# A change to a kernel

A Trainium2 kernel in raw Bass for eight cores. Each change is traced through the code before it is run; then its result is given, and at the end why.

## The inputs

From the reference program:

~~~python
D_MODEL = 1024
BATCH = 1
SEQ = 2048
DEPTH = 1
N_MIXERS = 2
ATTN_HEADS = 16
ATTN_KV_HEADS = 2
ATTN_HEAD_DIM = 64
WINDOW = 128
BLOCK = 128
ATTN_QKV_WIDTH = (ATTN_HEADS + 2 * ATTN_KV_HEADS) * ATTN_HEAD_DIM
MLSTM_HEADS = 8
MLSTM_QK_DIM = 64
MLSTM_V_DIM = 128
CHUNK = 64
MLSTM_IN_WIDTH = MLSTM_HEADS * (2 * MLSTM_QK_DIM + 2 * MLSTM_V_DIM) + 2 * MLSTM_HEADS
D_FF = 2816
CONV_WIDTH = 3
PLE_DIM = 256
LN_EPS = 1e-5
ALPHA = (2.0 * DEPTH) ** 0.25
BETA = (8.0 * DEPTH) ** -0.25
kernel_name = "hybrid_swa_sink_mlstm_convffn_deepnorm"
N_ATTN_LAYERS = _n_layers_of(0)
N_MLSTM_LAYERS = _n_layers_of(1)
_drawn_inputs = setup_inputs
def setup_inputs(seed: int = 0) -> dict:
    key = jax.random.key(seed)
    ks = jax.random.split(key, 24)
    nrm = lambda k, shape: jax.random.normal(k, shape, jnp.float32)
    NA, NM = N_ATTN_LAYERS, N_MLSTM_LAYERS
    f_bias = jnp.broadcast_to(jnp.linspace(3.0, 6.0, MLSTM_HEADS, dtype=jnp.float32), (NM, MLSTM_HEADS))
    mlstm_b_gates = jnp.concatenate(
        [0.1 * nrm(ks[8], (NM, MLSTM_HEADS)), f_bias + 0.1 * nrm(ks[9], (NM, MLSTM_HEADS))], axis=-1)
    return {
        "x": nrm(ks[0], (BATCH, SEQ, D_MODEL)),
        "p": nrm(ks[1], (DEPTH, BATCH, SEQ, PLE_DIM)),
        "attn_w_qkv": nrm(ks[2], (NA, D_MODEL, ATTN_QKV_WIDTH)) * D_MODEL ** -0.5,
        "attn_b_qkv": 0.02 * nrm(ks[3], (NA, ATTN_QKV_WIDTH)),
        "attn_sinks": 0.5 * nrm(ks[4], (NA, ATTN_HEADS)),
        "attn_w_o": nrm(ks[5], (NA, ATTN_HEADS * ATTN_HEAD_DIM, D_MODEL)) * (ATTN_HEADS * ATTN_HEAD_DIM) ** -0.5 * BETA,
        "mlstm_w_in": nrm(ks[6], (NM, D_MODEL, MLSTM_IN_WIDTH)) * D_MODEL ** -0.5,
        "mlstm_b_gates": mlstm_b_gates,
        "mlstm_w_out": nrm(ks[7], (NM, MLSTM_HEADS * MLSTM_V_DIM, D_MODEL)) * (MLSTM_HEADS * MLSTM_V_DIM) ** -0.5 * BETA,
        "ln1_g": 1.0 + 0.02 * nrm(ks[10], (DEPTH, D_MODEL)),
        "ln1_b": 0.02 * nrm(ks[11], (DEPTH, D_MODEL)),
        "ffn_w_up": nrm(ks[12], (DEPTH, D_MODEL, 2 * D_FF)) * D_MODEL ** -0.5,
        "ffn_conv_w": nrm(ks[13], (DEPTH, CONV_WIDTH, 2 * D_FF)) * CONV_WIDTH ** -0.5,
        "ffn_conv_b": 0.02 * nrm(ks[14], (DEPTH, 2 * D_FF)),
        "ffn_w_down": nrm(ks[15], (DEPTH, D_FF, D_MODEL)) * D_FF ** -0.5 * BETA,
        "ple_w": nrm(ks[16], (DEPTH, PLE_DIM, D_MODEL)) * PLE_DIM ** -0.5,
        "ple_gate_w": nrm(ks[17], (DEPTH, D_MODEL, D_MODEL)) * D_MODEL ** -0.5,
        "ple_gate_b": 0.02 * nrm(ks[18], (DEPTH, D_MODEL)),
        "ln2_g": 1.0 + 0.02 * nrm(ks[19], (DEPTH, D_MODEL)),
        "ln2_b": 0.02 * nrm(ks[20], (DEPTH, D_MODEL)),
    }
def setup_inputs(seed=0):
    import zlib
    import numpy as np
    out = dict(_drawn_inputs(seed))
    spreads = {}
    factors = {'attn_b_qkv': 5.879,
     'attn_sinks': 5.822,
     'ln1_g': 2.987,
     'ln1_b': 2.894,
     'ffn_conv_b': 6.984,
     'ple_gate_b': 64.0,
     'ln2_g': 8.07,
     'ln2_b': 8.379}
    for name, (base, spread) in spreads.items():
        noise = np.random.default_rng([zlib.crc32(name.encode()), seed]).standard_normal(out[name].shape)
        drawn = base * np.exp(spread * noise) if base else spread * noise
        out[name] = __import__('jax').numpy.asarray(drawn.astype(out[name].dtype))
    for name, factor in factors.items():
        out[name] = (out[name] * factor).astype(out[name].dtype)
    return out
~~~

## The kernel

This version passes the check below. Parts that the changes do not touch are left out, as marked.

~~~python
from contextlib import ExitStack
import numpy as np
import concourse.bass as bass
from concourse import mybir
F32 = mybir.dt.float32
F32R = mybir.dt.float32r
ALU = mybir.AluOpType
ACT = mybir.ActivationFunctionType
P = 128
CORES = 8
SEQ, D = 2048, 1024
HEADS, KV, HD = 16, 2, 64
PAIRS = HEADS // KV
FF, PLE = 2816, 256
WINDOW, CONV = 128, 3
KT = D // P
NF = FF // P
HALF = 512
TOK = SEQ // CORES
TB = TOK // P
HALO = CONV - 1
NQ = HALO + TOK
NK = WINDOW + NQ
HK = HALO + P
HR = HALO * PAIRS
# ... lines 26 to 28 left out
SLOPES = [2.0 ** (-8.0 * (h + 1) / HEADS) for h in range(HEADS)]
ORDER = ([("k", 0), ("q", 0), ("v", 0)] + [("q", j) for j in range(1, PAIRS)] + [("p", 0)]
# ... lines 31 to 33 left out
UNIT = {name: u for u, name in enumerate(ORDER)}
EARLY = 3
# ... lines 36 to 43 left out
C_BK = C_BQ + PAIRS
C_BV = C_BK + 1
C_END = C_BV + 1
T_DIST = 0
T_QS = T_DIST + TB * 2 * P
T_REAL = T_QS + PAIRS
T_END = T_REAL + 1
# ... lines 51 to 55 left out
Z_PARTS = [(0, 4), (4, 6), (6, 7), (7, 8)]
ZN_PARTS = [(0, 1), (1, 4), (4, 7), (7, 8)]
# ... lines 58 to 63 left out
def build(nc, xT, pT_in, w_qkv, w_o, w_ple, w_gate, w_up, w_down, columns, tables, halo_tables, sinks,
# ... lines 65 to 68 left out
    with ExitStack() as ctx:
# ... lines 70 to 79 left out
        def new(name, shape, dt=F32):
            return nc.alloc_sbuf_tensor_at(name, shape, dt, offset=room(size(shape)))
        def share(*tensors):
            place = room(max(sum(size(s) for _, s, _ in ts) for ts in tensors))
            made = []
            for ts in tensors:
                o = place
                for name, shape, dt in ts:
                    made.append(nc.alloc_sbuf_tensor_at(name, shape, dt, offset=o))
                    o += size(shape)
            return made
        raw = [new(f"raw{i}", [P, 1024]) for i in range(RAW)]
        split = [[new(f"w{i}{part}", [P, 1024], F32R) for part in ("h", "l")] for i in range(SPLIT)]
        x_raw = new("x_raw", [P, KT, NK])
        xh, xl, x1h, x1l = share([("xh", [P, KT, NK], F32R), ("xl", [P, KT, NK], F32R)],
                                 [("x1h", [P, KT, NQ], F32R), ("x1l", [P, KT, NQ], F32R)])
        qh, ql, g2_b, b2_b, gelu0, gelu1, acth0, acth1, acth2, actl0, actl1, actl2, tap0, tap1 = share(
            [("qh", [P, PAIRS, NQ], F32R), ("ql", [P, PAIRS, NQ], F32R)],
            [("g2_b", [P, D], F32), ("b2_b", [P, D], F32)] + [(f"gelu{i}", [P, TOK], F32) for i in range(2)]
            + [(f"act{part}{i}", [P, TOK], F32R) for part in "hl" for i in range(ACTS)]
# ... lines 100 to 106 stand in the diff
        ks = [new(f"k{part}", [P, NK], F32R) for part in ("h", "l")]
# ... lines 108 to 114 stand in the diff
        g1_b, b1_b, gate_bb = new("g1_b", [P, D]), new("b1_b", [P, D]), new("gate_bb", [P, D])
        cols, table = new("cols", [P, C_END]), new("table", [P, T_END])
        hal = new("hal", [P, H_END])
# ... lines 118 to 124 stand in the diff
        hsink, hm, hbias, hsmx, hesink, hden, hrden = (
            new(n, [P, KV]) for n in ("hsink", "hm", "hbias", "hsmx", "hesink", "hden", "hrden"))
        hmean, hvar = new("hmean", [P, HALO]), new("hvar", [P, HALO])
        hz, hsq = new("hz", [P, KT, HALO]), new("hsq", [P, KT, HALO])
        mhalf = new("mhalf", [P, HALO])
        stats, mv = new("stats", [P, TB, KT, 6]), new("mv", [P, TB, 2])
        rstd, shift = new("rstd", [P, TB, 1]), new("shift", [P, TB, 1])
        bank = [ctx.enter_context(nc.psum_tensor(f"bank{i}", [P, HALF], F32)) for i in range(8)]
        def sem(name):
            return ctx.enter_context(nc.semaphore(name))
        raw_in = [sem(f"raw_in{i}") for i in range(RAW)]
        early_in = [[sem(f"early_in{u}{i}") for i in range(2)] for u in range(EARLY)]
        early_hi, early_lo = sem("early_hi"), [sem("early_lo0"), sem("early_lo1")]
        x_in = [sem(f"x_in{i}") for i in range(KT)]
        cols_in, table_in, sinks_in, hal_in, p_in = (sem("cols_in"), sem("table_in"), sem("sinks_in"), sem("hal_in"),
                                                 sem("p_in"))
        rows1_in, rows2_in = sem("rows1_in"), sem("rows2_in")
        w_hi, w_lo_gp, w_lo_ve, w_used = sem("w_hi"), sem("w_lo_gp"), sem("w_lo_ve"), sem("w_used")
        const_ok, ident_ok, ones_ok = sem("const_ok"), sem("ident_ok"), sem("ones_ok")
        x_hi, x_lo, p_hi, p_lo = sem("x_hi"), sem("x_lo"), sem("p_hi"), sem("p_lo")
# ... lines 145 to 153 stand in the diff
        ple_ps, ple_ok = sem("ple_ps"), sem("ple_ok")
        z_ok, z_turned, z_read, ln1_ok, zn_ve, zn_act = sem("z_ok"), sem("z_turned"), sem("z_read"), sem("ln1_ok"), sem("zn_ve"), \
            sem("zn_act")
        x1_turned, x1_sum, x1_hi, x1_lo = sem("x1_turned"), sem("x1_sum"), sem("x1_hi"), sem("x1_lo")
        ln1_var, ln1_rstd, ln2_var, ln2_rstd, hz_var, hz_rstd = (sem("ln1_var"), sem("ln1_rstd"), sem("ln2_var"),
                                                                 sem("ln2_rstd"), sem("hz_var"), sem("hz_rstd"))
        hz_ps, hz_sq, hz_sum, hz_hi, hz_lo = sem("hz_ps"), sem("hz_sq"), sem("hz_sum"), sem("hz_hi"), sem("hz_lo")
        gate_ps, gate_sum, gate_sig, resid, rows1_ok = (sem("gate_ps"), sem("gate_sum"), sem("gate_sig"), sem("resid"),
                                                        sem("rows1_ok"))
# ... lines 163 to 169 stand in the diff
        def z_rows(b, n, end=None):
            end = end or n + 1
            if n == KT - 1:
                return bank[B_O[0]][:, b * P:(b + 1) * P]
            return bank[rows_bank(b, n // 4)][:, n % 4 * P:(n % 4 + end - n) * P]
        def q_bank(j):
            return bank[B_Q[(j + 1) % 2]]
        def up_bank(kind, f):
            return bank[f % 2 * 2 + (kind == "uu")]
        def used(kind, i):
            return w_used, UNIT[kind, i] + 1
# ... lines 181 to 184 left out
        def f32(ap):
            return ap.bitcast(F32)
        block = ctx.enter_context(nc.Block())
        @block.sync
        def _(sp):
# ... lines 190 to 197 left out
            def load_early(u, i):
                kind, n = ORDER[u]
                sp.dma_start(raw[u][:, i * HALF:(i + 1) * HALF],
                             weights[kind](n)[:, i * HALF:(i + 1) * HALF]).then_inc(early_in[u][i], 16)
# ... lines 202 to 205 left out
            sp.dma_start(cols[:, :], columns[:, :]).then_inc(cols_in, 16)
            for i in range(2):
                load_early(1, i)
            sp.dma_start(table[:, :], tables[:, :]).then_inc(table_in, 16)
            for i in range(2):
                load_early(2, i)
            sp.dma_start(sink_b[:, :, :].rearrange("p a j -> p (a j)"), sinks[0, :].partition_broadcast(P)).then_inc(sinks_in, 16)
# ... lines 213 to 215 left out
            sp.dma_start(p_raw[:, :, :], pT_in[:, :, :]).then_inc(p_in, 16)
# ... lines 217 to 227 left out
            for b, half, done, count in ((1, 0, y_ve, 1), (1, 1, y_ve, 2), (0, 0, y_gp, 1), (0, 1, y_ve, 3)):
                sp.wait_ge(done, count)
                sp.dma_start(out[b, :, half * HALF:(half + 1) * HALF],
                             y[:, b, half * HALF:(half + 1) * HALF]).then_inc(stored, 16)
            sp.wait_ge(stored, 16 * 2 * TB)
        @block.tensor
        def _(pe):
# ... lines 235 to 238 left out
            def stationary(u, o, x, x_ready=None):
                if u >= EARLY:
                    pe.wait_ge(*low_done(u))
                w = split[u % SPLIT]
                for k in range(KT):
                    if u < EARLY and k % (KT // 2) == 0:
                        pe.wait_ge(early_lo[k * 2 // KT], u + 1)
                    if x_ready == x_lo:
                        pe.wait_ge(x_lo, k + 1)
                    if x_ready == o_lo and k == PAIRS - 1:
                        pe.wait_ge(o_lo, PAIRS)
                    last = mm3(o, [blocks(w[i])[:, k, :] for i in range(2)], [x[i](k) for i in range(2)],
                               k == 0, k == KT - 1)
                last.then_inc(w_used, 1)
            def tokens(x, first, n):
                return [lambda k, i=i: x[i][:, k, first:first + n] for i in range(2)]
            def project_q(j):
                if j == 1:
                    pe.wait_ge(k_lo, 1)
                if j >= 2:
                    pe.wait_ge(q_lo, j - 1)
                stationary(UNIT["q", j], q_bank(j)[:, 0:NQ], tokens(xs, NK - NQ, NQ))
            def scores(j):
                pe.wait_ge(q_lo, j + 1)
                pe.wait_ge(k_lo, 1)
                if j >= 1:
                    pe.wait_ge(logits_ok, TB * j)
                for b in range(TB):
                    for n, (a, e) in enumerate(((0, 0), (0, 1), (1, 0))):
                        for h in range(KV):
                            last = pe.matmul(bank[B_QK[h]][:, b * 2 * P:(b + 1) * 2 * P],
                                             qs[a][h * HD:(h + 1) * HD, j, HALO + b * P:HALO + (b + 1) * P],
                                             ks[e][h * HD:(h + 1) * HD, HALO + b * P:HALO + (b + 2) * P],
                                             start=n == 0, stop=n == 2, skip_group_check=True)
                last.then_inc(qk_ps, 1)
            def turn_v():
# ... lines 275 to 311 stand in the diff
                    for h in range(KV):
                        last = pe.matmul(bank[B_Q[h]][:, 0:HK],
                                         hqs[a][h * HD:(h + 1) * HD, :],
                                         ks[e][h * HD:(h + 1) * HD, 0:HK],
                                         start=n == 0, stop=n == 2, skip_group_check=True)
                last.then_inc(h_qk, 1)
            def halo_turn_prob():
                pe.wait_ge(h_exp, 1)
                for h in range(KV):
                    pe.transpose(bank[B_Q[0]][:, h * HR:(h + 1) * HR], hprob[0:HR, h, HALO:HK], ident[0:HR, 0:HR])
                for h in range(KV):
                    last = pe.transpose(bank[B_Q[0]][0:HALO, (KV + h) * HR:(KV + h + 1) * HR], hprob[0:HR, h, 0:HALO],
                                        ident[0:HR, 0:HR])
                last.then_inc(h_turned, 1)
            def halo_weigh_v():
                pe.wait_ge(h_probT, 1)
                for h in range(KV):
                    s = slice(h * HD, (h + 1) * HD)
                    pe.matmul(bank[B_Q[1]][0:HR, s], hprobT[:, h, :], v[:, 0, s], start=True, stop=False,
                              skip_group_check=True)
# ... lines 332 to 334 left out
            def halo_turn_o():
                pe.wait_ge(h_o, 1)
                pe.transpose(bank[B_Q[0]][:, 0:HR], ho[0:HR, :], ident[0:HR, 0:HR]).then_inc(h_oT, 1)
            def embed(i, b, k):
                u = UNIT["p", i]
                if (b, k) == (0, 0):
                    pe.wait_ge(*low_done(u))
                    pe.wait_ge(p_lo, 1)
                if k == 0 and i == 0:
                    pe.wait_ge(logits_ok, TB * PAIRS)
# ... lines 345 to 354 left out
            def project_o(n):
                if n == 0:
                    pe.wait_ge(h_lo, 1)
                    pe.wait_ge(o_lo, PAIRS - 1)
# ... lines 359 to 381 left out
            def halo_mean(src):
                pe.matmul(bank[B_HALO][:, 0:KT * HALO], ones[:, :], src, start=True, stop=True,
                          skip_group_check=True).then_inc(hz_ps, 1)
# ... lines 385 to 408 left out
            def down(f):
                pe.wait_ge(*low_done(UNIT["d", f]))
# ... lines 411 to 417 left out
            def down_last():
                for b in range(TB):
                    for half in range(2):
                        for f in (NF - 2, NF - 1):
                            if (b, half) == (0, 0):
                                pe.wait_ge(*low_done(UNIT["d", f]))
                                pe.wait_ge(act_lo, f + 1)
                            last = down_part(f, b, half)
                        last.then_inc(down_ps, 1)
            pe.wait_ge(ones_ok, 1)
# ... lines 428 to 459 stand in the diff
                    turn_z(n - 1)
            embed(1, 0, 0)
            turn_z(KT - 1)
            embed(1, 0, 1)
            for k in range(2):
                embed(1, 1, k)
            keep_warm(WARM_LN1)
            turn_x1(0)
            turn_x1(1)
# ... lines 469 to 487 left out
        def _(sc):
            def copy(o, i):
                return sc.activation(o, i, ACT.Copy)
            def high(kind, i):
                u = UNIT[kind, i]
                sc.wait_ge(raw_in[u % RAW], 16 * (u // RAW + (u % RAW >= EARLY)))
                if u >= SPLIT:
                    sc.wait_ge(w_used, u - SPLIT + 1)
                copy(split[u % SPLIT][0][:, :], raw[u % RAW][:, :]).then_inc(w_hi, 1)
            def x_high(k):
                sc.wait_ge(x_in[k], 16)
                copy(xh[:, k, :], x_raw[:, k, :]).then_inc(x_hi, 1)
            def q_high(j):
                sc.wait_ge(q_sum, j + 1)
                copy(qh[:, j, :], q_bank(j)[:, 0:NQ]).then_inc(q_hi, 1)
            def exps(j):
# ... lines 504 to 515 stand in the diff
                    sc.activation(hprob[0:HR, h, :], hprob[0:HR, h, :], ACT.Exp, scale=hal[0:HR, H_SLOPE + h:H_SLOPE + h + 1],
                                  bias=hbias[0:HR, h:h + 1], accum_out=hden[0:HR, h:h + 1])
                sc.activation(hesink[0:HR, :], hsmx[0:HR, :], ACT.Exp).then_inc(h_exp, 1)
            def prob_out(j):
# ... lines 520 to 529 stand in the diff
                else:
                    sc.wait_ge(*used("p", i))
                copy(ple[:, b, i * HALF:(i + 1) * HALF], bank[B_PLE[b]][:, :]).then_inc(ple_ok, 1)
            def high_early(u, i):
                sc.wait_ge(early_in[u][i], 16)
                s = slice(i * HALF, (i + 1) * HALF)
                copy(split[u][0][:, s], raw[u][:, s]).then_inc(early_hi, 1)
            sc.wait_ge(ones_ok, 1)
            sc.activation(hesink[0:HR, :], ones[0:HR, 0:KV], ACT.Exp)
            for k in range(KT):
                x_high(k)
                if k in (0, 3):
                    high_early(0, k // 3)
            high_early(1, 0)
            high_early(1, 1)
            sc.wait_ge(k_sum, 1)
            copy(ks[0][:, :], bank[B_Q[0]][:, 0:NK]).then_inc(k_hi, 1)
            high_early(2, 0)
# ... lines 548 to 583 stand in the diff
                high("o", n)
            high("p", 1)
            for k in range(3):
                high("g", k)
            for b in range(TB):
                ple_out(1, b)
            sc.wait_ge(ln1_ok, 1)
            def normalise_z(part):
                n, end = ZN_PARTS[part]
                if part == len(ZN_PARTS) - 1:
                    sc.wait_ge(zn_ve, part + 1)
                sc.activation(zn[:, 1, n * P:end * P], z_rows(1, n, end), ACT.Identity, scale=rstd[:, 1, :],
                              bias=shift[:, 1, :]).then_inc(zn_act, 1)
            normalise_z(0)
            normalise_z(1)
            for k in range(KT):
                sc.wait_ge(x1_sum, k + 1)
                copy(x1h[:, k, HALO:NQ], bank[B_X1[k % 2]][:, 0:TOK]).then_inc(x1_hi, 1)
# ... lines 602 to 605 left out
                if k == KT - 2:
                    sc.wait_ge(hz_sum, 1)
                    copy(x1h[:, :, 0:HALO], hz[:, :, :]).then_inc(hz_hi, 1)
# ... lines 609 to 617 left out
            def new_tap(kind, a, f, free, done):
# ... lines 619 to 622 left out
                sc.activation(tap[a][:, :], up_bank(kind, f)[:, HALO:NQ], ACT.Identity, scale=cols[:, c + 2:c + 3],
                              bias=cols[:, c + 3:c + 4]).then_inc(done, 1)
            for f in range(NF):
# ... lines 626 to 632 left out
                sc.activation(gelu[f % 2][:, :], up_bank("ug", f)[:, 0:TOK], ACT.Gelu_apprx_tanh).then_inc(gelu_ok, 1)
# ... lines 634 to 638 left out
                copy(acts[f % ACTS][0][:, :], up_bank("uu", f)[:, 0:TOK]).then_inc(act_hi, 1)
# ... lines 640 to 644 left out
            for half in range(2):
                s = slice(half * HALF, (half + 1) * HALF)
                sc.activation(y[:, 0, s], y[:, 0, s], ACT.Identity, scale=rstd[:, 0, :], bias=shift[:, 0, :]).then_inc(y_act, 1)
        @block.vector
        def _(ve):
            def own():
                ve.drain()
            def low(kind, i):
                u = UNIT[kind, i]
                w = split[u % SPLIT]
                ve.wait_ge(w_hi, u + 1 - EARLY)
                ve.tensor_tensor(w[1][:, :], raw[u % RAW][:, :], f32(w[0][:, :]), ALU.subtract).then_inc(w_lo_ve, 1)
            def low_early(u, i):
                s = slice(i * HALF, (i + 1) * HALF)
                ve.wait_ge(early_hi, 2 * u + i + 1)
                ve.tensor_tensor(split[u][1][:, s], raw[u][:, s], f32(split[u][0][:, s]), ALU.subtract).then_inc(early_lo[i], 1)
            def add_q(j):
                ve.wait_ge(*used("q", j))
                ve.tensor_scalar(q_bank(j)[:, 0:NQ], q_bank(j)[:, 0:NQ], table[:, T_QS + j:T_QS + j + 1],
                                 bqs[:, j:j + 1], ALU.mult, ALU.add).then_inc(q_sum, 1)
# ... lines 665 to 708 stand in the diff
                if k == 0:
                    low_early(0, 0)
            low_early(1, 0)
            ve.wait_ge(cols_in, 16)
            ve.wait_ge(*used("k", 0))
            ve.tensor_scalar(bank[B_Q[0]][:, 0:NK], bank[B_Q[0]][:, 0:NK], cols[:, C_BK:C_BK + 1], None,
                             ALU.add).then_inc(k_sum, 1)
            ve.wait_ge(table_in, 16)
            ve.tensor_tensor(bqs[:, :], cols[:, C_BQ:C_BQ + PAIRS], table[:, T_QS:T_QS + PAIRS], ALU.mult)
            ve.wait_ge(k_hi, 1)
            ve.tensor_tensor(ks[1][:, :], bank[B_Q[0]][:, 0:NK], f32(ks[0][:, :]), ALU.subtract).then_inc(k_lo, 1)
            low_early(2, 0)
            own()
            add_q(0)
            low_q(0)
            ve.wait_ge(sinks_in, 16)
            ve.wait_ge(hal_in, 16)
            ve.tensor_scalar(nsink_b[:, :, :], sink_b[:, :, :], -1.0, None, ALU.mult)
# ... lines 727 to 737 stand in the diff
                    ve.wait_ge(h_qk, 1)
                    for h in range(KV):
                        ve.tensor_tensor_reduce(hprob[0:HR, h, :], bank[B_Q[h]][0:HR, 0:HK], hal[0:HR, H_DIST:H_DIST + HK],
                                                1.0, hsink[0:HR, h:h + 1], ALU.add, ALU.max, hm[0:HR, h:h + 1])
                    own()
                    ve.scalar_tensor_tensor(hbias[0:HR, :], hm[0:HR, :], -1.0, hal[0:HR, H_SLOPE:H_SLOPE + KV],
                                            ALU.mult, ALU.mult)
# ... lines 745 to 753 stand in the diff
                    ve.wait_ge(hq_zero, 1)
                    own()
# ... lines 756 to 784 stand in the diff
                for b in range(TB):
                    for n in range(first, end):
                        last = ln_stats(b, n, z_rows(b, n))
                return last
            def ln_var(b, parts):
                return ve.bn_aggr(mv[:, b, :], stats[:, b, 0:parts, :])
            def ln_shift(b):
                return ve.scalar_tensor_tensor(shift[:, b, :], mv[:, b, 0:1], -1.0, rstd[:, b, :], ALU.mult, ALU.mult)
            for n in range(KT):
                if n in (KT - 2, KT - 1):
                    first, end = Z_PARTS[n - KT + 2]
                    ve.wait_ge(z_turned, end)
                    ln1_stats(first, end).then_inc(z_read, 1)
                ve.wait_ge(*used("o", n))
                ve.scalar_tensor_tensor(x_raw[:, n, NK - NQ:NK], x_raw[:, n, NK - NQ:NK], ALPHA, bank[B_O[n % 2]][:, 0:NQ],
                                        ALU.mult, ALU.add).then_inc(z_ok, 1)
                if n % 2 == 0 and n + 3 < KT:
                    low("o", n + 3)
                if n == 1:
                    ve.wait_ge(rows1_in, 16 * 3)
                    ve.tensor_scalar(g1_b[:, :], g1_b[:, :], ALPHA, None, ALU.mult)
                    ve.tensor_scalar(b1_b[:, :], b1_b[:, :], ALPHA, None, ALU.mult).then_inc(rows1_ok, 1)
                if n == 5:
                    low("g", 1)
            for n, end in Z_PARTS[2:]:
                ve.wait_ge(z_turned, end)
# ... lines 811 to 818 left out
            def normalise_z(part):
                n, end = ZN_PARTS[part]
                ve.tensor_scalar(zn[:, 0, n * P:end * P], z_rows(0, n, end), mv[:, 0, 0:1], rstd[:, 0, :],
                                 ALU.subtract, ALU.mult).then_inc(zn_ve, 1)
            normalise_z(0)
            normalise_z(1)
            def add_x1(k):
                ve.wait_ge(x1_turned, k + 1)
                ve.tensor_scalar(bank[B_X1[k % 2]][:, 0:TOK], bank[B_X1[k % 2]][:, 0:TOK], cols[:, C_G1 + k:C_G1 + k + 1],
                                 cols[:, C_B1 + k:C_B1 + k + 1], ALU.mult, ALU.add).then_inc(x1_sum, 1)
# ... lines 829 to 835 left out
            def low_x1(k):
                ve.wait_ge(x1_hi, k + 1)
                ve.tensor_tensor(x1l[:, k, HALO:NQ], bank[B_X1[k % 2]][:, 0:TOK], f32(x1h[:, k, HALO:NQ]),
                                 ALU.subtract).then_inc(x1_lo, 1)
            def halo_ln1(k):
                if k == 1:
# ... lines 842 to 846 left out
                    ve.tensor_tensor(hsq[:, :, :], hz[:, :, :], hz[:, :, :], ALU.mult).then_inc(hz_sq, 1)
# ... lines 848 to 850 left out
                if k == 4:
# ... lines 852 to 858 left out
                    ve.tensor_scalar(hz[:, :, :], hz[:, :, :], table[:, T_REAL:T_REAL + 1], None, ALU.mult).then_inc(hz_sum, 1)
# ... lines 860 to 873 left out
            ve.tensor_tensor(x1l[:, :, 0:HALO], hz[:, :, :], f32(x1h[:, :, 0:HALO]), ALU.subtract).then_inc(hz_lo, 1)
            low("ug", 0)
            for half in range(2):
                s = slice(half * HALF, (half + 1) * HALF)
                for b in range(TB):
# ... lines 879 to 882 left out
                    ve.tensor_tensor(gate[:, b, s], bank[rows_bank(b, half)][:, :], gate_bb[:, s], ALU.add).then_inc(gate_sum, 1)
# ... lines 884 to 899 left out
            for f in range(NF):
# ... lines 901 to 905 left out
                ve.tensor_tensor(conv_u, conv_u, gelu[f % 2][:, :], ALU.mult).then_inc(prod_ok, 1)
# ... lines 907 to 911 left out
                ve.tensor_tensor(acts[f % ACTS][1][:, :], conv_u, f32(acts[f % ACTS][0][:, :]), ALU.subtract).then_inc(act_lo, 1)
# ... lines 913 to 931 left out
            for half in range(2):
                s = slice(half * HALF, (half + 1) * HALF)
                ve.scalar_tensor_tensor(y[:, 1, s], y[:, 1, s], rstd[:, 1, :], b2_b[:, s], ALU.mult, ALU.add).then_inc(y_ve, 1)
# ... lines 935 to 937 left out
            ve.tensor_tensor(y[:, 0, HALF:], y[:, 0, HALF:], b2_b[:, HALF:], ALU.add).then_inc(y_ve, 1)
        @block.gpsimd
        def _(gp):
            gp.memset(ones[:, :], 1.0 / D).then_inc(ones_ok, 1)
            gp.memset(ident[:, :], 0.0).then_inc(const_ok, 1)
# ... lines 943 to 946 left out
            gp.wait_ge(const_ok, 1)
            gp.affine_select(out=ident[:, :], in_=ident[:, :], compare_op=ALU.not_equal, fill=1.0, base=0,
                             pattern=[[-1, P]], channel_multiplier=1).then_inc(ident_ok, 1)
            def lows(first, end):
                for u in range(first, end):
                    if not low_on_vector(u):
                        w = split[u % SPLIT]
                        gp.wait_ge(w_hi, u + 1 - EARLY)
                        gp.tensor_tensor(w[1][:, :], raw[u % RAW][:, :], f32(w[0][:, :]), ALU.subtract).then_inc(w_lo_gp, 1)
            def inverse_deviation(o, var):
                gp.tensor_scalar(o, var, EPS, None, ALU.add)
                gp.drain()
                return gp.tensor_tensor(o, o, mhalf[:, 0:o.shape[-1]], ALU.pow)
            for u in range(EARLY):
# ... lines 961 to 970 stand in the diff
            gp.wait_ge(hz_var, 1)
            inverse_deviation(hvar[:, :], hvar[:, :]).then_inc(hz_rstd, 1)
            gp.wait_ge(rows1_ok, 1)
            for b in range(TB):
                gp.wait_ge(zn_act if b else zn_ve, len(ZN_PARTS))
                gp.tensor_tensor(y[:, b, :], zn[:, b, :], g1_b[:, :], ALU.mult)
                gp.drain()
                gp.tensor_tensor(y[:, b, :], y[:, b, :], b1_b[:, :], ALU.add).then_inc(resid, 1)
            lows(UNIT["ug", 0], len(ORDER))
            gp.wait_ge(rows2_in, 16 * 2)
            for b in range(TB):
                gp.wait_ge(ln2_var, b + 1)
                inverse_deviation(rstd[:, b, :], mv[:, b, 1:2]).then_inc(ln2_rstd, 1)
            gp.wait_ge(y_act, 1)
            gp.tensor_tensor(y[:, 0, 0:HALF], y[:, 0, 0:HALF], g2_b[:, 0:HALF], ALU.mult)
            gp.drain()
            gp.tensor_tensor(y[:, 0, 0:HALF], y[:, 0, 0:HALF], b2_b[:, 0:HALF], ALU.add).then_inc(y_gp, 1)
def halo_and_tokens(a, core, before):
    first = core * TOK - before
# ... lines 990 to 993 left out
def shape_tables(core):
# ... lines 995 to 997 left out
    table = np.zeros((P, T_END), np.float32)
# ... lines 999 to 1016 left out
def kernel(**inputs):
# ... lines 1018 to 1029 left out
        bq.transpose(0, 2, 1).reshape(P, PAIRS), bkv.T], axis=1)
# ... lines 1031 to 1043 left out
    for core in range(CORES):
        table, halo = shape_tables(core)
# ... lines 1046 to 1057 left out
~~~

## The check

Each version is built for the chip and then run in the instruction-level simulator with its race detector on. The run must end, and the outputs must be finite and agree with the reference within bounds. A version can fail by a data race, a semaphore race, a deadlock, NaN or inf, wrong values, a read of memory that it has not written, or a refusal by the build. The simulator fills memory that was never written with NaN and refuses most reads of bytes that still belong to an earlier tile. The race detector takes semaphore waits and drains, with what follows from them, as order. Queue order serves between TensorE's matmuls and transposes, except in the row-tile case below; on another engine it does not order a compute instruction's write after an earlier compute instruction's read, whatever the distance. It also counts as data races, when nothing orders them, two engines on one PSUM bank and 32-partition quadrant, reads included; two matmuls from different row tiles of one tiling mode into one bank and quadrant; and two Pool instructions in which different Q7 cores both read or both write the same 16 partitions, the cores being counted from each operand's start partition. A wait on an engine's compute instruction covers its earlier compute instructions. Most reads of SBUF or PSUM bytes last written under another tensor's name are refused, padding included.

## Change 1, to the kernel above

~~~diff
--- before.py
+++ after.py
@@ -100,7 +100,7 @@
             + [(f"tap{i}", [P, TOK], F32) for i in range(2)])
         oh, ol, zn, gate = share([("oh", [P, PAIRS, NQ], F32R), ("ol", [P, PAIRS, NQ], F32R)],
                                  [("zn", [P, TB, D], F32), ("gate", [P, TB, D], F32)])
-        prob, probT, y = share([("prob", [P, TB, KV, 2 * P], F32), ("probT", [P, TB, 2, KV, P], F32)],
+        prob, probT, y = share([("prob", [P, 2, TB, KV, 2 * P], F32), ("probT", [P, 2 * TB, KV, P], F32)],
                                [("y", [P, TB, D], F32)])
         xs, x1s, qs, os_ = (xh, xl), (x1h, x1l), (qh, ql), (oh, ol)
         acts, gelu, tap = ((acth0, actl0), (acth1, actl1), (acth2, actl2)), (gelu0, gelu1), (tap0, tap1)
@@ -108,7 +108,6 @@
         v_tmp = new("v_tmp", [P, NK])
         v = new("v", [P, TB + 1, P])
         v_first = new("v_first", [P, P])
-        o_tok = new("o_tok", [P, TB, KV * HD])
         ple = new("ple", [P, TB, D])
         p_raw = new("p_raw", [P, 2, TOK])
         ps_ = [new(f"p{part}", [P, 2, TOK], F32R) for part in ("h", "l")]
@@ -118,7 +117,7 @@
         ident, ones = new("ident", [P, P]), new("ones", [P, P])
         sink_b, nsink_b = new("sink_b", [P, KV, PAIRS]), new("nsink_b", [P, KV, PAIRS])
         bqs = new("bqs", [P, PAIRS])
-        negm, smx, esink, den, rden = (new(n, [P, 2, TB, KV]) for n in ("negm", "smx", "esink", "den", "rden"))
+        negm, esink, den, rden = (new(n, [P, 2, TB, KV]) for n in ("negm", "esink", "den", "rden"))
         hprob, hprobT, hprobT_first = new("hprob", [P, KV, HK]), new("hprobT", [P, KV, HR]), new("hprobT_first", [P, KV, HR])
         hqs = [new(f"hq{part}", [P, P], F32R) for part in ("h", "l")]
         ho = new("ho", [P, KV * HD])
@@ -145,9 +144,10 @@
         k_sum, k_hi, k_lo = sem("k_sum"), sem("k_hi"), sem("k_lo")
         v_sum, v_turned, v_ok = sem("v_sum"), sem("v_turned"), sem("v_ok")
         q_sum, q_hi, q_lo = sem("q_sum"), sem("q_hi"), sem("q_lo")
-        qk_ps, logits_ok, sink_arg, exps_ok = sem("qk_ps"), sem("logits_ok"), sem("sink_arg"), sem("exps_ok")
+        qk_ps, logits_ok, exps_ok, rden_ok, scaled_ok = (sem("qk_ps"), sem("logits_ok"), sem("exps_ok"), sem("rden_ok"),
+                                                         sem("scaled_ok"))
         esink_ok, prob_turned, probT_ok = sem("esink_ok"), sem("prob_turned"), [sem("probT_ok0"), sem("probT_ok1")]
-        pv_ps, o_ok, o_turned, o_hi, o_lo = sem("pv_ps"), sem("o_ok"), sem("o_turned"), sem("o_hi"), sem("o_lo")
+        pv_ps, o_lo = sem("pv_ps"), sem("o_lo")
         hq_zero, hq_ok = sem("hq_zero"), sem("hq_ok")
         h_qk, h_max, h_exp, h_turned, h_probT = sem("h_qk"), sem("h_max"), sem("h_exp"), sem("h_turned"), sem("h_probT")
         h_pv, h_o, h_oT, h_hi, h_lo = sem("h_pv"), sem("h_o"), sem("h_oT"), sem("h_hi"), sem("h_lo")
@@ -163,7 +163,7 @@
         tapg_ok, tapu_ok, convg_ok, gelu_ok = sem("tapg_ok"), sem("tapu_ok"), sem("convg_ok"), sem("gelu_ok")
         prod_ok, act_hi, act_lo, down_ps = sem("prod_ok"), sem("act_hi"), sem("act_lo"), sem("down_ps")
         ln2_ok, y_act, y_ve, y_gp, stored = sem("ln2_ok"), sem("y_act"), sem("y_ve"), sem("y_gp"), sem("stored")
-        B_Q, B_QK, B_PT, B_PV, B_OT = (0, 1), (2, 3), (4, 5), 6, 7
+        B_Q, B_QK, B_PT, B_PV, B_V, B_VT = (0, 1), (2, 3), (4, 5), (6, 7), 6, 7
         B_O, B_X1, B_PLE, B_HALO = (0, 1), (1, 2), (2, 3), 3
         def rows_bank(b, half):
             return 4 + 2 * half + b
@@ -275,37 +275,30 @@
                 pe.wait_ge(v_sum, 1)
                 pe.wait_ge(ident_ok, 1)
                 for i in range(TB + 1):
-                    pe.transpose(bank[B_OT][:, i * P:(i + 1) * P], v_tmp[:, HALO + i * P:HALO + (i + 1) * P], ident[:, :])
-                pe.transpose(bank[B_OT][0:HALO, HALF - P:HALF], v_tmp[:, 0:HALO], ident[:, :]).then_inc(v_turned, 1)
+                    pe.transpose(bank[B_VT][:, i * P:(i + 1) * P], v_tmp[:, HALO + i * P:HALO + (i + 1) * P], ident[:, :])
+                pe.transpose(bank[B_VT][0:HALO, HALF - P:HALF], v_tmp[:, 0:HALO], ident[:, :]).then_inc(v_turned, 1)
             def turn_prob(j):
                 for b in range(TB):
-                    pe.wait_ge(exps_ok, j * TB + b + 1)
+                    pe.wait_ge(scaled_ok, j * TB + b + 1)
                     if j >= 1:
                         pe.wait_ge(probT_ok[b], j)
                     for kt in range(2):
                         for h in range(KV):
                             last = pe.transpose(bank[B_PT[b]][:, (2 * kt + h) * P:(2 * kt + h + 1) * P],
-                                                prob[:, b, h, kt * P:(kt + 1) * P], ident[:, :])
+                                                prob[:, j % 2, b, h, kt * P:(kt + 1) * P], ident[:, :])
                     last.then_inc(prob_turned, 1)
             def weigh_v(j):
                 pe.wait_ge(v_ok, 1)
-                if j >= 1:
-                    pe.wait_ge(o_ok, j)
+                if j >= 2:
+                    pe.wait_ge(o_lo, j - 1)
                 for b in range(TB):
                     pe.wait_ge(probT_ok[b], j + 1)
+                for t, first, end in ((1, 0, TOK), (0, 0, P), (2, P, TOK)):
+                    slots = slice(1, 3) if t == 1 else slice(t * 3 // 2, t * 3 // 2 + 1)
                     for h in range(KV):
-                        for kt in range(2):
-                            last = pe.matmul(bank[B_PV][:, (b * KV + h) * HD:(b * KV + h + 1) * HD],
-                                             probT[:, b, kt, h, :], v[:, b + kt, h * HD:(h + 1) * HD],
-                                             start=kt == 0, stop=kt == 1, skip_group_check=True)
+                        last = pe.matmul(bank[B_PV[j % 2]][h * HD:(h + 1) * HD, first:end], v[:, t, h * HD:(h + 1) * HD],
+                                         probT[:, slots, h, :], start=t == 1, stop=t == 2, skip_group_check=True)
                 last.then_inc(pv_ps, 1)
-            def turn_o(j):
-                pe.wait_ge(o_ok, j + 1)
-                if j >= 1:
-                    pe.wait_ge(o_lo, j)
-                for b in range(TB):
-                    last = pe.transpose(bank[B_OT][:, b * P:(b + 1) * P], o_tok[:, b, :], ident[:, :])
-                last.then_inc(o_turned, 1)
             def halo_scores():
                 pe.wait_ge(hq_ok, 1)
                 for n, (a, e) in enumerate(((0, 0), (0, 1), (1, 0))):
@@ -428,32 +421,30 @@
             keep_warm(WARM_START)
             stationary(UNIT["k", 0], bank[B_Q[0]][:, 0:NK], tokens(xs, 0, NK), x_lo)
             project_q(0)
-            stationary(UNIT["v", 0], bank[B_PV][:, 0:NK], tokens(xs, 0, NK))
+            stationary(UNIT["v", 0], bank[B_V][:, 0:NK], tokens(xs, 0, NK))
             for j in range(PAIRS - 1):
                 scores(j)
                 if j == 0:
                     turn_v()
+                project_q(j + 1)
                 if j >= 2:
-                    turn_o(j - 2)
-                project_q(j + 1)
+                    weigh_v(j - 2)
                 if j >= 1:
-                    weigh_v(j - 1)
-                turn_prob(j)
+                    turn_prob(j - 1)
             scores(PAIRS - 1)
             halo_scores()
-            turn_o(PAIRS - 3)
-            weigh_v(PAIRS - 2)
+            weigh_v(PAIRS - 3)
+            turn_prob(PAIRS - 2)
             for k in range(2):
                 embed(0, 0, k)
+            weigh_v(PAIRS - 2)
+            halo_turn_prob()
             turn_prob(PAIRS - 1)
-            halo_turn_prob()
-            turn_o(PAIRS - 2)
             halo_weigh_v()
-            weigh_v(PAIRS - 1)
             halo_turn_o()
             for k in range(2):
                 embed(0, 1, k)
-            turn_o(PAIRS - 1)
+            weigh_v(PAIRS - 1)
             for n in range(KT):
                 project_o(n)
                 if n >= 1:
@@ -504,12 +495,14 @@
                 for b in range(TB):
                     sc.wait_ge(logits_ok, j * TB + b + 1)
                     for h in range(KV):
-                        last = sc.activation(prob[:, b, h, :], prob[:, b, h, :], ACT.Exp, scale=-1.0,
+                        last = sc.activation(prob[:, j % 2, b, h, :], prob[:, j % 2, b, h, :], ACT.Exp, scale=-1.0,
                                              bias=negm[:, j % 2, b, h:h + 1], accum_out=den[:, j % 2, b, h:h + 1])
                     last.then_inc(exps_ok, 1)
             def exp_sink(j):
-                sc.wait_ge(sink_arg, j + 1)
-                sc.activation(esink[:, j % 2], smx[:, j % 2], ACT.Exp).then_inc(esink_ok, 1)
+                for h in range(KV):
+                    last = sc.activation(esink[:, j % 2, :, h:h + 1], negm[:, j % 2, :, h:h + 1], ACT.Exp,
+                                         bias=sink_b[:, h, j:j + 1])
+                last.then_inc(esink_ok, 1)
             def halo_exps():
                 sc.wait_ge(h_max, 1)
                 for h in range(KV):
@@ -520,10 +513,7 @@
                 sc.wait_ge(prob_turned, j * TB + 1)
                 if j >= 1:
                     sc.wait_ge(pv_ps, j)
-                copy(probT[:, 0].rearrange("p a h q -> p (a h q)"), bank[B_PT[0]][:, :]).then_inc(probT_ok[0], 1)
-            def o_high(j):
-                sc.wait_ge(o_turned, j + 1)
-                copy(oh[:, j, HALO:NQ], bank[B_OT][:, 0:TOK]).then_inc(o_hi, 1)
+                copy(probT[:, 0:2].rearrange("p a h q -> p (a h q)"), bank[B_PT[0]][:, :]).then_inc(probT_ok[0], 1)
             def ple_out(i, b):
                 if b == 0:
                     sc.wait_ge(ple_ps, i + 1)
@@ -548,36 +538,33 @@
             high_early(2, 1)
             q_high(0)
             high("q", 1)
+            high("q", 2)
             for j in range(PAIRS):
-                if j >= 1:
-                    prob_out(j - 1)
-                if j + 2 < PAIRS:
-                    high("q", j + 2)
-                elif j + 2 == PAIRS:
+                if j >= 2:
+                    prob_out(j - 2)
+                if j + 3 < PAIRS:
+                    high("q", j + 3)
+                elif j + 3 == PAIRS:
                     high("p", 0)
                 else:
-                    high("o", 0)
-                    high("o", 1)
+                    high("o", j + 2 - PAIRS)
                 if j == 0:
                     sc.wait_ge(v_turned, 1)
-                    copy(v[:, :, :].rearrange("p t d -> p (t d)"), bank[B_OT][:, 0:HALF - P])
-                    copy(v_first[0:HALO, :], bank[B_OT][0:HALO, HALF - P:HALF]).then_inc(v_ok, 1)
+                    copy(v[:, :, :].rearrange("p t d -> p (t d)"), bank[B_VT][:, 0:HALF - P])
+                    copy(v_first[0:HALO, :], bank[B_VT][0:HALO, HALF - P:HALF]).then_inc(v_ok, 1)
                 if j == 1:
                     sc.wait_ge(p_in, 16)
                     copy(ps_[0][:, :, :], p_raw[:, :, :]).then_inc(p_hi, 1)
                 exps(j)
-                if j >= 2:
-                    o_high(j - 2)
                 if j == PAIRS - 1:
                     halo_exps()
-                exp_sink(j)
                 if j + 1 < PAIRS:
                     q_high(j + 1)
+                exp_sink(j)
+            prob_out(PAIRS - 2)
             prob_out(PAIRS - 1)
-            o_high(PAIRS - 2)
             sc.wait_ge(h_oT, 1)
             copy(oh[:, :, 0:HALO], bank[B_Q[0]][:, 0:HR].rearrange("p (t j) -> p j t", t=HALO)).then_inc(h_hi, 1)
-            o_high(PAIRS - 1)
             for b in range(TB):
                 ple_out(0, b)
             for n in range(2, KT):
@@ -665,44 +652,34 @@
             def low_q(j):
                 ve.wait_ge(q_hi, j + 1)
                 ve.tensor_tensor(ql[:, j, :], q_bank(j)[:, 0:NQ], f32(qh[:, j, :]), ALU.subtract).then_inc(q_lo, 1)
-            def logits(j):
-                ve.wait_ge(qk_ps, j + 1)
-                if j >= 1:
-                    ve.wait_ge(prob_turned, TB * j)
-                for b in range(TB):
-                    for h in range(KV):
-                        last = ve.tensor_tensor_reduce(prob[:, b, h, :], bank[B_QK[h]][:, b * 2 * P:(b + 1) * 2 * P],
-                                                       table[:, T_DIST + b * 2 * P:T_DIST + (b + 1) * 2 * P],
-                                                       -SLOPES[h * PAIRS + j], nsink_b[:, h, j:j + 1],
-                                                       ALU.add, ALU.min, negm[:, j % 2, b, h:h + 1])
-                    last.then_inc(logits_ok, 1)
-                own()
-                ve.tensor_tensor(smx[:, j % 2], negm[:, j % 2],
-                                 sink_b[:, :, j].unsqueeze(1).to_broadcast([P, TB, KV]), ALU.add).then_inc(sink_arg, 1)
+            def logits(j, b):
+                if b == 0:
+                    ve.wait_ge(qk_ps, j + 1)
+                    if j >= 2:
+                        ve.wait_ge(prob_turned, TB * (j - 1))
+                for h in range(KV):
+                    last = ve.tensor_tensor_reduce(prob[:, j % 2, b, h, :], bank[B_QK[h]][:, b * 2 * P:(b + 1) * 2 * P],
+                                                   table[:, T_DIST + b * 2 * P:T_DIST + (b + 1) * 2 * P],
+                                                   -SLOPES[h * PAIRS + j], nsink_b[:, h, j:j + 1],
+                                                   ALU.add, ALU.min, negm[:, j % 2, b, h:h + 1])
+                last.then_inc(logits_ok, 1)
             def inverse(j):
                 ve.wait_ge(exps_ok, TB * (j + 1))
                 ve.wait_ge(esink_ok, j + 1)
                 ve.tensor_tensor(den[:, j % 2], den[:, j % 2], esink[:, j % 2], ALU.add)
                 own()
-                ve.reciprocal(rden[:, j % 2], den[:, j % 2])
-                own()
+                ve.reciprocal(rden[:, j % 2], den[:, j % 2]).then_inc(rden_ok, 1)
             def prob_out(j):
                 ve.wait_ge(prob_turned, j * TB + 2)
                 if j >= 1:
                     ve.wait_ge(pv_ps, j)
-                ve.tensor_copy(probT[:, 1].rearrange("p a h q -> p (a h q)"), bank[B_PT[1]][:, :]).then_inc(probT_ok[1], 1)
-            def normalise(j):
+                ve.tensor_copy(probT[:, 2:4].rearrange("p a h q -> p (a h q)"), bank[B_PT[1]][:, :]).then_inc(probT_ok[1], 1)
+            def out_o(j):
+                pv = bank[B_PV[j % 2]][:, 0:TOK]
                 ve.wait_ge(pv_ps, j + 1)
-                if j >= 1:
-                    ve.wait_ge(o_turned, j)
-                ve.tensor_tensor(o_tok[:, :, :].rearrange("p b (h d) -> p (b h) d", h=KV),
-                                 bank[B_PV][:, 0:TB * KV * HD].rearrange("p (c d) -> p c d", d=HD),
-                                 rden[:, j % 2].rearrange("p b h -> p (b h)").unsqueeze(2).to_broadcast([P, TB * KV, HD]),
-                                 ALU.mult).then_inc(o_ok, 1)
-            def low_o(j):
-                ve.wait_ge(o_hi, j + 1)
-                ve.tensor_tensor(ol[:, j, HALO:NQ], bank[B_OT][:, 0:TOK], f32(oh[:, j, HALO:NQ]),
-                                 ALU.subtract).then_inc(o_lo, 1)
+                ve.tensor_copy(oh[:, j, HALO:NQ], pv)
+                own()
+                ve.tensor_tensor(ol[:, j, HALO:NQ], pv, f32(oh[:, j, HALO:NQ]), ALU.subtract).then_inc(o_lo, 1)
             for k in range(KT):
                 ve.wait_ge(x_hi, k + 1)
                 ve.tensor_tensor(xl[:, k, :], x_raw[:, k, :], f32(xh[:, k, :]), ALU.subtract).then_inc(x_lo, 1)
@@ -727,11 +704,14 @@
             ve.tensor_tensor(hsink[0:HR, :], hal[0:HR, H_SINK:H_SINK + KV], hal[0:HR, H_INV:H_INV + KV], ALU.mult)
             own()
             ve.wait_ge(*used("v", 0))
-            ve.tensor_scalar(v_tmp[:, :], bank[B_PV][:, 0:NK], cols[:, C_BV:C_BV + 1], None, ALU.add).then_inc(v_sum, 1)
+            ve.tensor_scalar(v_tmp[:, :], bank[B_V][:, 0:NK], cols[:, C_BV:C_BV + 1], None, ALU.add).then_inc(v_sum, 1)
             for j in range(PAIRS):
+                if j >= 2:
+                    prob_out(j - 2)
+                logits(j, 0)
                 if j >= 1:
-                    prob_out(j - 1)
-                logits(j)
+                    inverse(j - 1)
+                logits(j, 1)
                 if j + 1 < PAIRS:
                     add_q(j + 1)
                 if j == PAIRS - 1:
@@ -745,9 +725,7 @@
                     own()
                     ve.tensor_tensor(hsmx[0:HR, :], hal[0:HR, H_SINK:H_SINK + KV], hbias[0:HR, :], ALU.add).then_inc(h_max, 1)
                 if j >= 2:
-                    low_o(j - 2)
-                if j >= 1:
-                    inverse(j - 1)
+                    out_o(j - 2)
                 if j + 1 < PAIRS:
                     low_q(j + 1)
                 if j + 1 == PAIRS - 1:
@@ -756,29 +734,28 @@
                     for i in range(2):
                         last = ve.tensor_copy(hqs[i][:, 0:HR].rearrange("d (t j) -> d j t", t=HALO), f32(qs[i][:, :, 0:HALO]))
                     last.then_inc(hq_ok, 1)
-                if j >= 1:
-                    normalise(j - 1)
+            prob_out(PAIRS - 2)
+            inverse(PAIRS - 1)
+            out_o(PAIRS - 2)
             ve.wait_ge(h_turned, 1)
             ve.tensor_copy(hprobT[:, :, :].rearrange("p h r -> p (h r)"), bank[B_Q[0]][:, 0:KV * HR])
             ve.tensor_copy(hprobT_first[0:HALO, :, :].rearrange("p h r -> p (h r)"),
                            bank[B_Q[0]][0:HALO, KV * HR:2 * KV * HR]).then_inc(h_probT, 1)
-            prob_out(PAIRS - 1)
-            low_o(PAIRS - 2)
             ve.wait_ge(h_exp, 1)
             ve.tensor_tensor(hden[0:HR, :], hden[0:HR, :], hesink[0:HR, :], ALU.add)
             own()
             ve.reciprocal(hrden[0:HR, :], hden[0:HR, :])
-            inverse(PAIRS - 1)
+            prob_out(PAIRS - 1)
+            own()
             ve.wait_ge(h_pv, 1)
             ve.tensor_tensor(ho[0:HR, :].rearrange("r (h d) -> r h d", h=KV),
                              bank[B_Q[1]][0:HR, 0:KV * HD].rearrange("r (h d) -> r h d", h=KV),
                              hrden[0:HR, :].unsqueeze(2).to_broadcast([HR, KV, HD]), ALU.mult).then_inc(h_o, 1)
-            normalise(PAIRS - 1)
             ve.wait_ge(h_hi, 1)
             ve.tensor_tensor(ol[:, :, 0:HALO], bank[B_Q[0]][:, 0:HR].rearrange("p (t j) -> p j t", t=HALO),
                              f32(oh[:, :, 0:HALO]), ALU.subtract).then_inc(h_lo, 1)
             low("o", 1)
-            low_o(PAIRS - 1)
+            out_o(PAIRS - 1)
             def ln_stats(b, part, src):
                 return ve.bn_stats(stats[:, b, part, :], src)
             def ln1_stats(first, end):
@@ -961,10 +938,26 @@
                 gp.wait_ge(early_hi, 2 * u + 2)
                 gp.tensor_tensor(split[u][1][:, HALF:], raw[u][:, HALF:], f32(split[u][0][:, HALF:]),
                                  ALU.subtract).then_inc(early_lo[1], 1)
-            lows(EARLY, UNIT["q", 3])
-            gp.wait_ge(p_hi, 1)
-            gp.tensor_tensor(ps_[1][:, :, :], p_raw[:, :, :], f32(ps_[0][:, :, :]), ALU.subtract).then_inc(p_lo, 1)
-            lows(UNIT["q", 3], UNIT["g", 3])
+            def scale(j):
+                gp.wait_ge(rden_ok, j + 1)
+                for b in range(TB):
+                    for h in range(KV):
+                        last = gp.tensor_scalar(prob[:, j % 2, b, h, :], prob[:, j % 2, b, h, :],
+                                                rden[:, j % 2, b, h:h + 1], 1.0, ALU.mult, ALU.mult)
+                    last.then_inc(scaled_ok, 1)
+            lows(EARLY, UNIT["q", 4])
+            for j in range(PAIRS):
+                scale(j)
+                if j + 4 < PAIRS:
+                    lows(UNIT["q", j + 4], UNIT["q", j + 4] + 1)
+                elif j + 4 == PAIRS:
+                    lows(UNIT["p", 0], UNIT["p", 0] + 1)
+                elif j + 3 == PAIRS:
+                    lows(UNIT["o", 0], UNIT["o", 0] + 1)
+                if j == 1:
+                    gp.wait_ge(p_hi, 1)
+                    gp.tensor_tensor(ps_[1][:, :, :], p_raw[:, :, :], f32(ps_[0][:, :, :]), ALU.subtract).then_inc(p_lo, 1)
+            lows(UNIT["o", 1], UNIT["g", 3])
             gp.wait_ge(ln1_var, 1)
             inverse_deviation(rstd[:, :, 0], mv[:, :, 1]).then_inc(ln1_rstd, 1)
             lows(UNIT["g", 3], UNIT["ug", 0])
~~~

### Trace

1. Hunks in order.
 - prob gains a j%2 axis, [P,2,TB,KV,2P]; probT becomes [P,2*TB,KV,P].
 - o_tok and smx are removed.
 - Semaphores sink_arg, o_ok, o_turned and o_hi go; rden_ok and scaled_ok come.
 - B_PV becomes banks (6,7), with B_V=6 and B_VT=7.
 - PE: turn_prob waits scaled_ok; weigh_v writes a transposed output on 64 partitions per head; turn_o is gone; the loop is reordered.
 - ACT: exps is indexed by j%2, exp_sink reads negm with bias sink_b, the weight highs run one unit earlier, prob_out runs two behind.
 - VE: logits is split by b, inverse increments rden_ok, out_o replaces normalise and low_o, some own() calls go.
 - Pool: scale(j) is interleaved with lows.

2. Space. prob is 8192 B and probT 4096 B, so the shared place grows from 8192 to 12288 B. o_tok frees 1024 B and smx 32 B, leaving about 3 KiB of growth. RAW and SPLIT are left out, so the total cannot be formed. y (8192 B) now lies over prob only, and is written by Pool after zn_ve or zn_act, long after the last transpose.

3. Does weigh_v pair the right blocks? turn_prob(b) puts kt,h at column (2kt+h)*P. `probT[:, 0:2]` takes b=0 and `probT[:, 2:4]` takes b=1, so slot = 2b+kt. The old product paired it with v[b+kt]: slots 0,1,2,3 with v tiles 0,1,1,2. In the new loop, t=1 takes slots 1:3 over columns 0:256; t=0 gives 0*3//2=0 over 0:128; t=2 gives 3 over 128:256. All four pairs match, and the columns are the query tokens.

4. Do the accumulation bits hold? t=1 comes first with start=True and covers 0:256, clearing the bank for the quadrants of its h and setting all the columns. t=0 and t=2 then add. h=0 writes quadrants 0-1, h=1 quadrants 2-3, so one start cannot clear the other (zero region in the Trainium skill's PSUM page). K is 128 in all six, so there are no differing row tiles. Output start partitions 0 and 64 are legal. The moving operand is [P,2,P] against [64,256]: 256 elements on each side. The Trainium skill does not say whether shapes must match in rank, which leaves some doubt.

5. Is the normalisation equal? prob has query rows on partitions, rden[:, j%2, b, h] is per query, and scaling before the transpose equals dividing after. esink = exp(negm + sink) is what smx gave. negm[:, j%2, :, h:h+1] is [P,2,1] and sink_b[:, h, j:j+1] is [P,1]. sinks_in is waited by VE before any logits_ok, and ACT waits on logits_ok in exps(j), so sink_b is ordered for ACT.

6. prob reuse. logits(2,0) waits `prob_turned, TB * (j - 1)` = 2, both transposes of j=0. At j=7 it waits 12, turn_prob(5) done; same parity. The Pool in-place scale lies between: rden_ok follows exps_ok, and scaled_ok precedes the transpose.

7. Small buffers at parity.
 - negm: logits(j) overwrites what exps(j-2) and exp_sink(j-2) read. inverse(j-2) on VE waited for exps_ok and esink_ok in iteration j-1.
 - den and esink: ACT rewrites them at j after logits_ok of j, which covers inverse(j-2), drained or not, because a wait covers earlier VE instructions. exp_sink(j) follows the same wait.
 - rden: inverse(j) must follow scale(j-2). It runs in iteration j+1, after logits(j+1,0) waited prob_turned 2j, hence scaled(j-1). inverse(7) follows prob_out(6), which waited 14.

8. PV banks. Bank 6 held the v projection, read by VE for v_sum; bank 7 held the v transposes, read by ACT. weigh_v waits v_ok, which follows both. weigh_v(2) waits o_lo 1, so out_o(0) has finished with bank 6; weigh_v(7) waits 6, out_o(5). out_o reads pv twice and drains between writing and reading oh. Its subtract has one PSUM input, and the copy is a VE fp32 to F32R write; ql already shows VE F32R output. turn_z into banks 4 to 7 is in partly omitted code; the visible z_ok comes after out_o(7) on VE.

9. probT and the PT banks. prob_out(j) waits pv_ps j, so weigh_v(j-1) has read probT. turn_prob(j) waits probT_ok[b] j before rewriting bank 4 or 5. ACT reads only bank 4 and VE only bank 5.

10. Removed drains. bqs and nsink_b are each followed by a kept own() before their readers. rden no longer has a VE reader. hrden is written, then prob_out(7), then own(), then the ho product reads it. hqs copies ql after the kept own(). hm, hbias and hden keep theirs.

11. Deadlock, first trips. PE 0: scores(0), turn_v, project_q(1). ACT raises w_hi for q1, q2 and q3, and Pool takes those lows before scale(0). VE 1: logits(1,0) needs scores(1); inverse(0) needs esink_ok 1, after q_high(1), which needs add_q(1) in VE iteration 0. Then rden_ok 1, scale(0), turn_prob(0) in PE iteration 1.

12. Middle trip j=4. PE: scores(4) needs logits_ok 8; project_q(5) needs low q5, after scale(1); weigh_v(2) needs both prob_out(2), at the head of ACT and VE iteration 4, which need turn_prob(2) from PE iteration 3. turn_prob(3) needs inverse(3), after logits(4,0). out_o(2) needs weigh_v(2). The Pool low after scale(j) needs the high in ACT iteration j+1, whose prob_out(j-1) needs only scale(j-1). Even with RAW=3, the load of q7 would need only low q4.

13. Last trips. ACT highs: p0 at j=5, o0 at 6, o1 at 7, in the former order. Pool: p0 after scale(4), o0 after scale(5), and o1 is low("o",1) on VE. PE: scores(7), halo_scores, weigh_v(5), turn_prob(6), embed waiting logits_ok 16, weigh_v(6), halo_turn_prob, turn_prob(7), halo_weigh_v, halo_turn_o, embed, weigh_v(7). VE: out_o(5), prob_out(6), inverse(7), out_o(6), h_turned, prob_out(7) needing 16, h_pv, h_hi, out_o(7). Each waits on something earlier in the others' queues: inverse(7) precedes out_o(6), and scale(7) can feed turn_prob(7). ACT's prob_out(6), prob_out(7), then h_oT agree with PE. project_o waits o_lo 7 and later 8, and eight increments come.

14. Pool legality. scale touches SBUF only, a pointer scalar and an immediate, all from partition 0, so each Q7 core keeps its own partitions. oh halo columns (ACT) and the token columns (VE) are disjoint bytes.

15. Weighing. No fault is found on the printed lines. Remaining doubts are the 3 KiB of space and the two-slot moving operand. The riskiest new access is VE rewriting prob[j%2] while PE or Pool may still use it, closed by `ve.wait_ge(prob_turned, TB * (j - 1))`. The forecast is a pass.

Verdict before the run: it passes the check (chance of passing: 83 in 100).

### Result

The version passed the check. It also gave the right result on a Trainium2 chip.

## Why change 1 passed

A near version failed with a data race:

~~~text
RaceCondition: Single-core race (core 0)
READ(hrden_129) without proper synchronization with prior op WRITE(hrden_129) which is DVE instruction #146, but this READ is only synchronized with DVE instructions through #145.
Prior Instruction I-3783 : DVE Reciprocal out=[dt.float32@hrden_129_set:[[2, 16], [1, 2]]] in=[dt.float32@hden_128_set:[[2, 16], [1, 2]]] 
Current Instruction I-3788 : DVE TensorTensor wait:S[h_pv]>=1 out=[dt.float32@ho_122_set:[[128, 16], [1, 128]]] in=[dt.float32@bank1_set:[[512, 16], [1, 128]], dt.float32@hrden_129_set:[[2, 16], [1, 2], [0, 64]]] op=AluOpType.mult  update:S[h_o]++1
~~~

From that version to this one:

~~~diff
--- before.py
+++ after.py
@@ -747,4 +747,5 @@
             ve.reciprocal(hrden[0:HR, :], hden[0:HR, :])
             prob_out(PAIRS - 1)
+            own()
             ve.wait_ge(h_pv, 1)
             ve.tensor_tensor(ho[0:HR, :].rearrange("r (h d) -> r h d", h=KV),
~~~

The step most easily broken is the halo normalisation. `ve.reciprocal(hrden[0:HR, :], hden[0:HR, :])` writes `hrden`, and the multiply into `ho` reads it on the same engine. In the old code `inverse(PAIRS - 1)` stood between them, with its own drains. The change moves that call up and puts `prob_out(PAIRS - 1)` and a new `own()` there.

The near version lacks only that `own()`. Its message names the pair: Reciprocal I-3783 writes `hrden`, TensorTensor I-3788 reads it, ordered only through DVE #145 while the writer is #146. The wait on `h_pv` does not help: before it the PE waits for `h_probT`, which VectorE raises ahead of the reciprocal. The `probT_ok[1]` increment after the reciprocal is first awaited by `weigh_v(PAIRS - 1)`, which follows `halo_weigh_v()`. So only the drain orders the pair.

The deciding rule is the check's, seen in the message: a same-engine read after write needs a wait or drain. The Trainium skill's VectorE page measured stale reads with nothing between, and none with one intervening op; `prob_out(PAIRS - 1)` is such an op, so harm from the near version on a chip is unclear and not run.

Elsewhere `ve.wait_ge(prob_turned, TB * (j - 1))` protects the reused `prob[j % 2]`: at j=2 it waits for 2, at j=7 for 12.

The trace in hindsight. Step 10 decided it: it found `hrden` written, then `prob_out(7)`, then `own()`, then the read, the pair of the near failure. Step 12 is false where it says "prob_out(j-1) needs only scale(j-1)": for j of at least 2 ACT's copy also waits `sc.wait_ge(pv_ps, j)`, here value j-1, so `weigh_v(j-2)`. That product is issued in PE iteration j, so no cycle follows. The "Even with RAW=3" remark is a guess, and step 2's sizes rest on a left-out `size` and total. The result settles the space doubt of about 3 KiB (4096 - 1056 = 3040 B) and step 4's two-slot moving operand, both accepted.

To carry over. When a call that held drains is moved out from between a VectorE write and its read, check that a drain still stands there, or that a semaphore wait there follows the write rather than an earlier instruction.
